# Mixer query, key and retention transposes moved from TensorE and PSUM to 16-bit half-word DMA transposes through reused SBUF buffers

A Trainium2 kernel in raw Bass, reviewed for correctness before it was run.

## The reference

~~~python
import math
import jax, jax.numpy as jnp
from jax import lax
import numpy as np
D_MODEL = 1024
BATCH = 1
SEQ = 256
DEPTH = 2
D_MIX = D_MODEL
DIFF_HEADS = 4
DIFF_QK_DIM = D_MIX // 16
DIFF_V_DIM = 2 * DIFF_QK_DIM
RET_HEADS = 4
RET_K_DIM = D_MIX // 16
RET_V_DIM = D_MIX // 8
D_FF = ((8 * D_MODEL // 3 + 255) // 256) * 256
Q_BLOCK = 128
RET_CHUNK = 128
NORM_EPS = 1e-6
HALF_STEP = 0.5
LAMBDA_INIT_STD = 0.1
DIFF_QK_W = DIFF_HEADS * 2 * DIFF_QK_DIM
DIFF_V_W = DIFF_HEADS * DIFF_V_DIM
RET_QK_W = RET_HEADS * RET_K_DIM
RET_V_W = RET_HEADS * RET_V_DIM
IN_COLS = 2 * DIFF_QK_W + DIFF_V_W + 2 * RET_QK_W + 2 * RET_V_W
OUT_ROWS = DIFF_V_W + RET_V_W
kernel_name = 'hymba_diffattn_retention_macaron'
def rmsnorm(x, g):
    xf = x.astype(jnp.float32)
    y = xf * lax.rsqrt(jnp.mean(xf * xf, axis=-1, keepdims=True) + NORM_EPS)
    return (y * g.astype(jnp.float32)).astype(x.dtype)
def head_rms(x):
    return x * lax.rsqrt(jnp.mean(x * x, axis=-1, keepdims=True) + NORM_EPS)
def swiglu(x, w_gate, w_up, w_down):
    return (jax.nn.silu(x @ w_gate) * (x @ w_up)) @ w_down
def alibi_slopes(n_heads):
    return jnp.asarray(2.0 ** (-8.0 * np.arange(1, n_heads + 1) / n_heads), dtype=jnp.float32)
def retention_log_decay(n_heads):
    return jnp.asarray(np.log(1.0 - 2.0 ** (-5.0 - np.arange(n_heads))), dtype=jnp.float32)
def diff_heads(t, B, S):
    return jnp.transpose(t.reshape(B, S, DIFF_HEADS, 2, DIFF_QK_DIM), (0, 2, 3, 1, 4))
def diff_attention(q, k, v, lam, lam_init, subln_g):
    B, H, _, S, d = q.shape
    dv = v.shape[-1]
    nb = S // Q_BLOCK
    scale = d ** -0.5
    slopes = alibi_slopes(H)
    key_pos = jnp.arange(S)
    q_blocks = jnp.moveaxis(q.reshape(B, H, 2, nb, Q_BLOCK, d), 3, 0)
    g = subln_g.astype(jnp.float32)
    def block(args):
        idx, qb = args
        q_pos = idx * Q_BLOCK + jnp.arange(Q_BLOCK)
        dist = (q_pos[:, None] - key_pos[None, :]).astype(jnp.float32)
        bias = -slopes[:, None, None] * dist
        s = jnp.einsum('bhcqd,bhckd->bhcqk', qb, k).astype(jnp.float32) * scale + bias[None, :, None]
        s = jnp.where(dist >= 0, s, -jnp.inf)
        p = jax.nn.softmax(s, axis=-1)
        probs = p[:, :, 0] - lam * p[:, :, 1]
        o = jnp.einsum('bhqk,bhkv->bhqv', probs.astype(v.dtype), v).astype(jnp.float32)
        return head_rms(o) * g * (1.0 - lam_init)
    out = lax.map(block, (jnp.arange(nb), q_blocks))
    return jnp.transpose(out, (1, 0, 3, 2, 4)).reshape(B, S, H * dv)
def retention(q, k, v):
    B, S, H, dk = q.shape
    dv = v.shape[-1]
    C = RET_CHUNK
    N = S // C
    lg = retention_log_decay(H)
    q = q.reshape(B, N, C, H, dk)
    k = k.reshape(B, N, C, H, dk) * (dk ** -0.5)
    v = v.reshape(B, N, C, H, dv)
    pos = jnp.arange(C, dtype=jnp.float32)
    rel = pos[:, None] - pos[None, :]
    intra = jnp.where(rel >= 0, jnp.exp(lg[:, None, None] * rel), 0.0)
    scores = jnp.einsum('bnihd,bnjhd->bnhij', q, k) * intra
    inner = jnp.einsum('bnhij,bnjhv->bnihv', scores, v)
    tail = jnp.exp(lg[:, None] * (C - 1.0 - pos))
    kv = jnp.einsum('bnjhd,bnjhv,hj->nbhdv', k, v, tail)
    chunk_decay = jnp.exp(lg * C)[None, :, None, None]
    def step(state, kv_n):
        return state * chunk_decay + kv_n, state
    _, prev = lax.scan(step, jnp.zeros(kv.shape[1:], kv.dtype), kv)
    head = jnp.exp(lg[:, None] * (pos + 1.0))
    cross = jnp.einsum('bnihd,nbhdv,hi->bnihv', q, prev, head)
    o = (inner + cross).astype(jnp.float32)
    return head_rms(o).reshape(B, S, H * dv)
def setup_inputs(seed: int = 0) -> dict:
    key = jax.random.key(seed)
    ks = jax.random.split(key, 20)
    f32 = jnp.float32
    def normal(k, shape, scale):
        return jax.random.normal(k, shape, f32) * scale
    def gain(k, shape):
        return 1.0 + 0.02 * jax.random.normal(k, shape, f32)
    return {
        'x': normal(ks[0], (BATCH, SEQ, D_MODEL), 1.0),
        'norm_ffn1': gain(ks[1], (DEPTH, D_MODEL)),
        'w1_gate': normal(ks[2], (DEPTH, D_MODEL, D_FF), D_MODEL ** -0.5),
        'w1_up': normal(ks[3], (DEPTH, D_MODEL, D_FF), D_MODEL ** -0.5),
        'w1_down': normal(ks[4], (DEPTH, D_FF, D_MODEL), D_FF ** -0.5),
        'norm_mix': gain(ks[5], (DEPTH, D_MODEL)),
        'w_in': normal(ks[6], (DEPTH, D_MODEL, IN_COLS), D_MODEL ** -0.5),
        'lambda_q1': normal(ks[7], (DEPTH, DIFF_QK_DIM), LAMBDA_INIT_STD),
        'lambda_k1': normal(ks[8], (DEPTH, DIFF_QK_DIM), LAMBDA_INIT_STD),
        'lambda_q2': normal(ks[9], (DEPTH, DIFF_QK_DIM), LAMBDA_INIT_STD),
        'lambda_k2': normal(ks[10], (DEPTH, DIFF_QK_DIM), LAMBDA_INIT_STD),
        'diff_subln': gain(ks[11], (DEPTH, DIFF_V_DIM)),
        'w_out': normal(ks[12], (DEPTH, OUT_ROWS, D_MODEL), OUT_ROWS ** -0.5),
        'norm_ffn2': gain(ks[13], (DEPTH, D_MODEL)),
        'w2_gate': normal(ks[14], (DEPTH, D_MODEL, D_FF), D_MODEL ** -0.5),
        'w2_up': normal(ks[15], (DEPTH, D_MODEL, D_FF), D_MODEL ** -0.5),
        'w2_down': normal(ks[16], (DEPTH, D_FF, D_MODEL), D_FF ** -0.5),
        'norm_final': gain(ks[17], (D_MODEL,)),
    }
def reference(x, norm_ffn1, w1_gate, w1_up, w1_down, norm_mix, w_in, lambda_q1, lambda_k1, lambda_q2, lambda_k2, diff_subln, w_out, norm_ffn2, w2_gate, w2_up, w2_down, norm_final):
    B, S, _ = x.shape
    split_at = np.cumsum([DIFF_QK_W, DIFF_QK_W, DIFF_V_W, RET_QK_W, RET_QK_W, RET_V_W]).tolist()
    for l in range(DEPTH):
        x = x + HALF_STEP * swiglu(rmsnorm(x, norm_ffn1[l]), w1_gate[l], w1_up[l], w1_down[l])
        h = rmsnorm(x, norm_mix[l])
        proj = h @ w_in[l]
        dq, dk, dv, rq, rk, rv, rg = jnp.split(proj, split_at, axis=-1)
        lam_init = 0.8 - 0.6 * math.exp(-0.3 * l)
        lam = (jnp.exp(jnp.sum(lambda_q1[l].astype(jnp.float32) * lambda_k1[l].astype(jnp.float32)))
               - jnp.exp(jnp.sum(lambda_q2[l].astype(jnp.float32) * lambda_k2[l].astype(jnp.float32)))
               + lam_init)
        v_heads = jnp.transpose(dv.reshape(B, S, DIFF_HEADS, DIFF_V_DIM), (0, 2, 1, 3))
        o_diff = diff_attention(diff_heads(dq, B, S), diff_heads(dk, B, S), v_heads, lam, lam_init, diff_subln[l])
        o_ret = retention(rq.reshape(B, S, RET_HEADS, RET_K_DIM),
                          rk.reshape(B, S, RET_HEADS, RET_K_DIM),
                          rv.reshape(B, S, RET_HEADS, RET_V_DIM))
        o_ret = jax.nn.silu(rg.astype(jnp.float32)) * o_ret
        mixed = jnp.concatenate([o_diff, o_ret], axis=-1).astype(x.dtype)
        x = x + mixed @ w_out[l]
        x = x + HALF_STEP * swiglu(rmsnorm(x, norm_ffn2[l]), w2_gate[l], w2_up[l], w2_down[l])
    return rmsnorm(x, norm_final)
_drawn_inputs = setup_inputs
def setup_inputs(seed=0):
    import zlib
    import numpy as np
    out = dict(_drawn_inputs(seed))
    spreads = {}
    factors = {'norm_ffn1': 3.58,
     'lambda_q2': 4.459,
     'diff_subln': 13.26,
     'norm_ffn2': 5.569,
     'norm_final': 8.251}
    for name, (base, spread) in spreads.items():
        noise = np.random.default_rng([zlib.crc32(name.encode()), seed]).standard_normal(out[name].shape)
        drawn = base * np.exp(spread * noise) if base else spread * noise
        out[name] = __import__('jax').numpy.asarray(drawn.astype(out[name].dtype))
    for name, factor in factors.items():
        out[name] = (out[name] * factor).astype(out[name].dtype)
    return out
~~~

## The kernel before

This version passed the check below.

Parts that the change does not touch are left out, as marked.

~~~python
from contextlib import ExitStack
import numpy as np
import concourse.bass as bass
from concourse import mybir
F32 = mybir.dt.float32
F32R = mybir.dt.float32r
BF16 = mybir.dt.bfloat16
U16 = mybir.dt.uint16
ALU = mybir.AluOpType
ACT = mybir.ActivationFunctionType
P = 128
D, SEQ, DEPTH = 1024, 256, 2
TT = SEQ // P
KT = D // P
F = ((8 * D // 3 + 255) // 256) * 256
CH = 256
STEPS = F // CH
HEADS = 4
QK = D // 16
V = 2 * QK
EPS = 1e-6
MASKED = -3.0e38
SCALE = QK ** -0.5
PIECE = 2048
RAW, SLOTS = 3, 6
AHEAD = 2
FFN_PIECES = 3 * STEPS
PROJ = 6
MIX_PIECES = 2 * (PROJ - 1) + 4 + 4
MIX0 = FFN_PIECES
FFN2 = MIX0 + MIX_PIECES
LP = FFN2 + FFN_PIECES
assert LP % SLOTS == 0 and STEPS % 2 == 1
LOOPED = (STEPS - 3) // 2
W0 = 2 * (PROJ - 1) + 4
SLOPES = [2.0 ** (-8.0 * (h + 1) / HEADS) for h in range(HEADS)]
LOG_DECAY = [float(np.log(1.0 - 2.0 ** (-5.0 - h))) for h in range(HEADS)]
LAM_INIT = [0.8 - 0.6 * float(np.exp(-0.3 * l)) for l in range(DEPTH)]
def build(nc, x_in, norm_ffn1, w1_gate, w1_up, w1_down, norm_mix, w_in, lam_q1, lam_k1, lam_q2, lam_k2,
          subln, w_out, norm_ffn2, w2_gate, w2_up, w2_down, norm_final, out):
    ctx = ExitStack()
    with ctx:
        def sb(name, shape, dt=F32):
            return ctx.enter_context(nc.sbuf_tensor(name, shape, dt))
        def sem(name):
            return ctx.enter_context(nc.semaphore(name))
# ... lines 47 to 57 left out
        silu_g = hid[:, 0:512].rearrange("p (t n) -> p t n", t=TT)
        hidden = hid[:, 512:1024].rearrange("p (t n) -> p t n", t=TT)
        dv = sb("dv", [P, TT, 512])
        rqk = sb("rqk", [P, TT, 512])
        rv = sb("rv", [P, TT, 512])
        gate = sb("gate", [P, TT, 512])
        qT = sb("qT", [P, HEADS, SEQ])
        kT = sb("kT", [P, HEADS, SEQ])
        rT = sb("rT", [P, 4, SEQ])
        bias8 = sb("bias8", [P, HEADS, SEQ])
        decay = sb("decay", [P, HEADS, SEQ])
        ident = sb("ident", [P, P])
        halves = kT[:, 0:2, :].rearrange("p a n -> p (a n)").bitcast(U16).rearrange("p (t h n) -> p t h n", t=TT, h=2)
        halvesT = kT[:, 2:4, :].rearrange("p a n -> p (a n)").bitcast(U16).rearrange("p (t h n) -> p t h n", t=TT, h=2)
        hidT = qT[:, 2:4, :]
        lams = qT[:, 0:2, :].rearrange("p a (b n) -> p (a b) n", b=2)
        gsub2 = sb("gsub2", [P, DEPTH, V])
        gsub = sb("gsub", [P, V])
        st = sb("st", [P, 64])
        ssq, rstd, tmp = st[:, 0:2], st[:, 2:4], st[:, 4:8]
        neg_half = st[:, 8:12]
        lam_dot, lam_exp, neg_init, neg_lam = st[:, 12:16], st[:, 16:20], st[:, 20:22], st[:, 22:23]
        mx, nmx, sums, rec = (st[:, a:a + 8] for a in (24, 32, 40, 48))
        hn = sb("hn", [P, 48])
        h_ssq, h_tmp, h_rstd = hn[:, 0:16], hn[:, 16:32], hn[:, 32:48]
        junk = rT[:, :, :].rearrange("p a n -> p (a n)")
        dq_dk = wide
        gain_rows = rv[0:3 * DEPTH * KT, 0, 0:P]
        gain = gate[:, :, :].rearrange("p t n -> p (t n)")
        def z(h, c, a, b):
            o = ((h % 2) * 2 + c) * 384
# ... lines 89 to 95 left out
        acc = [ctx.enter_context(nc.psum_tensor(f"acc{i}", [P, 512], F32)) for i in range(4)]
        gu = [ctx.enter_context(nc.psum_tensor(f"gu{i}", [P, 512], F32)) for i in range(2)]
        tp = [ctx.enter_context(nc.psum_tensor(f"tp{i}", [P, 512], F32)) for i in range(2)]
# ... lines 99 to 104 left out
        lam_loaded, gain_loaded, out_stored = (sem(n) for n in ("lam_loaded", "gain_loaded", "out_stored"))
        consts_made, pool_steps, decay_exp, lam_steps, lam_exped = (sem(n) for n in ("consts_made", "pool_steps", "decay_exp", "lam_steps", "lam_exped"))
        hi_done = sem("hi_done")
        lo_done = sem("lo_done")
        slot_free = sem("slot_free")
        acc_ready, x_new, xg_done, sq_done, rstd_done, xT_psum, xT_hi_done, xT_lo_done = (
            sem(n) for n in ("acc_ready", "x_new", "xg_done", "sq_done", "rstd_done", "xT_psum", "xT_hi_done", "xT_lo_done"))
        rstd_tmp, normed = sem("rstd_tmp"), sem("normed")
        gu_ready, silu_done, hidden_done, hT_psum, hT_hi_done, hT_lo_done = (
            sem(n) for n in ("gu_ready", "silu_done", "hidden_done", "hT_psum", "hT_hi_done", "hT_lo_done"))
        pool_seen, halves_seen = sem("pool_seen"), sem("halves_seen")
        halvesT_loaded = [sem(f"halvesT_loaded{i}") for i in range(TT)]
        halves_done, hidT_done, dT_hi_done, dT_lo_done = (sem(n) for n in ("halves_done", "hidT_done", "dT_hi_done", "dT_lo_done"))
        proj_ready, proj_read = sem("proj_ready"), sem("proj_read")
        qkT_psum, qkT_done = sem("qkT_psum"), sem("qkT_done")
        scores_ready, max_done, negmax_done, exp_done, rec_steps, probs_part, probs_done = (
            sem(n) for n in ("scores_ready", "max_done", "negmax_done", "exp_done", "rec_steps", "probs_part", "probs_done"))
        probsT_psum, probsT_done, pv_ready, o_sq_done, o_rstd_done, o_done = (
            sem(n) for n in ("probsT_psum", "probsT_done", "pv_ready", "o_sq_done", "o_rstd_done", "o_done"))
        ret_ready, retT_done, ro_ready, ro_sq_done, ro_rstd_done, ro_done = (
            sem(n) for n in ("ret_ready", "retT_done", "ro_ready", "ro_sq_done", "ro_rstd_done", "ro_done"))
        head_tmp = sem("head_tmp")
        mT_psum, mT_hi_done, mT_lo_done = sem("mT_psum"), sem("mT_hi_done"), sem("mT_lo_done")
        layer_vals, scores_seen = sem("layer_vals"), sem("scores_seen")
        block = ctx.enter_context(nc.Block())
        PHASES = 3
        @block.sync
        def _(sp):
            sp.sem_inc(lo_done, RAW)
            sp.dma_start(x[:, 0, :], x_in[0, 0:P, :]).then_inc(x_loaded[0], 16)
            def load(layer, it, pos, srcs, n=PIECE):
                sp.wait_ge(lo_done, LP * layer + SLOTS * it + pos + 1)
                dst = raw[:, pos % RAW, 0:n]
                for half, src in enumerate(srcs):
                    if len(srcs[0].shape) == 3 and srcs[0].shape[1] == 4:
                        d = dst.rearrange("p (k g n) -> p k g n", k=4, g=2)[:, :, half, :]
                    else:
                        d = dst[:, half * n // 2:(half + 1) * n // 2]
                        if len(src.shape) == 3:
                            d = d.rearrange("p (k n) -> p k n", k=src.shape[1])
                    sp.dma_start(d, src).then_inc(raw_loaded[pos % RAW], 16)
            def ffn(layer, base, wg, wu, wd):
                def load_gu(it, pos, j):
# ... lines 148 to 151 left out
                def load_first():
                    for pos in range(AHEAD):
                        sp.wait_ge(lo_done, LP * layer + pos + 1)
                        for part, loaded in enumerate((half_loaded, raw_loaded)):
                            dst = raw[:, pos, part * 1024:(part + 1) * 1024].rearrange("p (k g n) -> p k g n", k=2, g=2)
                            for g, w in enumerate((wg, wu)):
                                rows = slice(pos * 512 + part * 256, pos * 512 + (part + 1) * 256)
                                sp.dma_start(dst[:, :, g, :], w[layer, rows, 0:CH].rearrange("(k p) n -> p k n", p=P)).then_inc(loaded[pos], 16)
                def load_down(it, pos, j):
                    load(layer, it, base + pos, [wd[layer, bass.ds(j * CH + k * P, P), :] for k in range(2)])
# ... lines 162 to 195 left out
        def _(pool):
            def entry(q, tt):
                pool.wait_ge(sq_done, TT * q + tt + 1)
                nc.gpsimd.tensor_scalar(tmp[:, tt:tt + 1], ssq[:, tt:tt + 1], 1.0 / D, EPS, ALU.mult, ALU.add).then_inc(rstd_tmp, 1)
                pool.wait_ge(rstd_tmp, TT * q + tt + 1)
                nc.gpsimd.tensor_tensor(rstd[:, tt:tt + 1], tmp[:, tt:tt + 1], neg_half[:, 0:1], ALU.pow).then_inc(rstd_done, 1)
            def head_factor(layer, i, when, count, done):
                fs = slice(4 * i, 4 * i + 4)
                pool.wait_ge(when, count)
                nc.gpsimd.tensor_scalar(h_tmp[:, fs], h_ssq[:, fs], 1.0 / V, EPS, ALU.mult, ALU.add).then_inc(head_tmp, 1)
                pool.wait_ge(head_tmp, 4 * layer + i + 1)
                nc.gpsimd.tensor_tensor(h_rstd[:, fs], h_tmp[:, fs], neg_half, ALU.pow).then_inc(done, 1)
            def turn_out(d, e, tt):
                pool.wait_ge(hidden_done, e + 1)
                pool.sem_inc(pool_seen, 1)
                nc.gpsimd.tensor_copy(halves[:, tt, :, :], hidden[:, tt, :].bitcast(U16).rearrange("p (n h) -> p h n", h=2)).then_inc(halves_done, 1)
            def turn_back(d, tt):
                pool.wait_ge(halvesT_loaded[tt], 8 * (d - tt) + 16)
                pool.sem_inc(pool_seen, 1)
                nc.gpsimd.tensor_copy(hidT[:, tt, :].bitcast(U16).rearrange("p (n h) -> p h n", h=2), halvesT[:, tt, :, :]).then_inc(hidT_done, 1)
            def step(d, e, again=True):
                for tt in range(TT):
                    turn_out(d + tt, e + tt, tt)
                for tt in range(TT):
                    if again:
                        pool.wait_ge(dT_lo_done, d + tt - 1)
                    turn_back(d + tt, tt)
            def ffn(layer, f):
# ... lines 224 to 227 left out
                with pool.Fori(1 if i else 5, STEPS - 1) as s_:
                    step(2 * s_ + d0, 2 * s_ + e0)
            nc.gpsimd.memset(ident[:, :], 0.0).then_inc(pool_steps, 1)
            nc.gpsimd.memset(neg_half, -0.5).then_inc(pool_steps, 1)
            pool.wait_ge(pool_steps, 2)
            nc.gpsimd.affine_select(out=ident[:, :], in_=ident[:, :], compare_op=ALU.not_equal, fill=1.0, base=0,
                                    pattern=[[-1, P]], channel_multiplier=1).then_inc(consts_made, 1)
            nc.gpsimd.iota(decay[:, :, :], pattern=[[0, HEADS], [1, SEQ]], base=0, channel_multiplier=-1,
                           allow_small_or_imprecise_dtypes=True).then_inc(pool_steps, 1)
            for l in range(DEPTH):
                nc.gpsimd.memset(neg_init[:, l:l + 1], -LAM_INIT[l]).then_inc(pool_steps, 1)
            nc.gpsimd.iota(bias8[:, :, :], pattern=[[0, HEADS], [-1, SEQ]], base=P, channel_multiplier=1,
                           allow_small_or_imprecise_dtypes=True).then_inc(pool_steps, 1)
            pool.wait_ge(pool_steps, 4 + DEPTH)
            for h in range(HEADS):
                nc.gpsimd.tensor_scalar(bias8[:, h, :], bias8[:, h, :], -SLOPES[h] / SCALE, None, ALU.mult).then_inc(pool_steps, 1)
            pool.wait_ge(pool_steps, 4 + HEADS + DEPTH)
            nc.gpsimd.affine_select(out=bias8[:, :, :], in_=bias8[:, :, :], compare_op=ALU.is_ge, fill=MASKED, base=P,
                                    pattern=[[0, HEADS], [-1, SEQ]], channel_multiplier=1).then_inc(consts_made, 1)
            for tt in range(TT):
                entry(0, tt)
            step(0, 0, False)
            pool.wait_ge(decay_exp, HEADS)
            nc.gpsimd.tensor_scalar(decay[:, :, :], decay[:, :, :], SCALE, None, ALU.mult).then_inc(pool_steps, 1)
            step(2, 2)
            pool.wait_ge(pool_steps, 5 + HEADS + DEPTH)
            nc.gpsimd.affine_select(out=decay[:, :, :], in_=decay[:, :, :], compare_op=ALU.is_ge, fill=0.0, base=0,
                                    pattern=[[0, HEADS], [1, SEQ]], channel_multiplier=-1).then_inc(consts_made, 1)
            step(4, 4)
            for i, lam in enumerate((lam_q1, lam_k1, lam_q2, lam_k2)):
                pool.dma_start(lams[:, i, :], lam.rearrange("l n -> (l n)").partition_broadcast(P)).then_inc(lam_loaded, 16)
            pool.dma_start(gsub2[:, :, :].rearrange("p l n -> p (l n)"),
                           subln.rearrange("l n -> (l n)").partition_broadcast(P)).then_inc(lam_loaded, 16)
            step(6, 6)
            step(8, 8)
            pool.wait_ge(lam_loaded, 16 * 5)
            pairs = lams.rearrange("p (m b) (l n) -> p m b l n", b=2, l=DEPTH)
            dots = pairs[:, :, 0, :, :]
            nc.gpsimd.tensor_tensor(dots, dots, pairs[:, :, 1, :, :], ALU.mult).then_inc(lam_sums, 1)
            for i in range(6):
                n = QK >> (i + 1)
                dst = dots[:, :, :, 0:n] if n > 1 else lam_dot.rearrange("p (l m n) -> p m l n", m=2, n=1)
                pool.wait_ge(lam_sums, i + 1)
                nc.gpsimd.tensor_tensor(dst, dots[:, :, :, 0:n], dots[:, :, :, n:2 * n], ALU.add).then_inc(lam_sums, 1)
            for l in range(DEPTH):
                nc.gpsimd.tensor_scalar(gsub2[:, l, :], gsub2[:, l, :], 1.0 - LAM_INIT[l], None, ALU.mult).then_inc(lam_sums, 1)
            def mixer_and_ffn2_entry(layer):
                for tt in range(TT):
                    entry(3 * layer + 1, tt)
                for pair in range(2):
                    head_factor(layer, pair, o_sq_done, 2 * layer + pair + 1, o_rstd_done)
                for tt in range(TT):
                    head_factor(layer, 2 + tt, ro_sq_done, 2 * layer + tt + 1, ro_rstd_done)
                for tt in range(TT):
                    entry(3 * layer + 2, tt)
            for layer in range(DEPTH):
                if layer:
                    for tt in range(TT):
                        entry(3 * layer, tt)
                ffn(layer, 0)
                mixer_and_ffn2_entry(layer)
                if layer == DEPTH - 1:
                    pool.wait_ge(ro_done, TT * DEPTH)
                    pool.dma_start(gain, norm_final[:].partition_broadcast(P)).then_inc(gain_loaded, 16)
                ffn(layer, 1)
            for tt in range(TT):
                entry(3 * DEPTH, tt)
        @block.scalar
        def _(act):
# ... lines 297 to 334 left out
            def ffn(layer, f, base):
                i = 2 * layer + f
                s0, d0 = STEPS * i, 2 * (STEPS - 1) * i
                def silu(s_, tt, it, pos):
# ... lines 339 to 342 left out
                    nc.scalar.activation(silu_g[:, tt, :], gu[tt][:, 0:CH], ACT.Silu, scale=rstd[:, tt:tt + 1]).then_inc(silu_done, 1)
                def turn(d, tt):
                    act.wait_ge(halves_done, d + 1)
                    act.sem_inc(halves_seen, 1)
                    act.dma_start(halvesT[:, tt, :, :].rearrange("p h (k n) -> p (h k) n", k=2),
                                  halves[:, tt, :, :].rearrange("p h n -> p (h n)"), transpose=True).then_inc(halvesT_loaded[tt], 16)
                def turned_hi(d, par, tt):
                    act.wait_ge(hidT_done, d + 1)
                    nc.scalar.activation(aT_hi[:, 2 * par:2 * par + 2, tt * P:(tt + 1) * P],
                                         hidT[:, tt, :].rearrange("p (k n) -> p k n", k=2), ACT.Copy).then_inc(dT_hi_done, 1)
                def last_hi(par, tt):
                    act.wait_ge(hT_psum, 2 * i + tt + 1)
                    nc.scalar.activation(aT_hi[:, 2 * par:2 * par + 2, tt * P:(tt + 1) * P],
                                         tp[tt][:, 0:CH].rearrange("p (k n) -> p k n", k=2), ACT.Copy).then_inc(hT_hi_done, 1)
                def step(s_, d, par, it, pos, nxt):
                    silu(s_, 0, it, pos)
# ... lines 359 to 390 left out
                last_step(s0 + STEPS - 1, 0, 0, FFN_PIECES - 3, last_lots)
            def head_squares(n, src, done):
                dst, half = h_ssq[:, 4 * n:4 * n + 4], n % 2
                for i in range(4):
                    ins = nc.scalar.activation(junk[:, (4 * half + i) * P:(4 * half + i + 1) * P], src[:, i * P:(i + 1) * P], ACT.Square, accum_out=dst[:, i:i + 1])
                ins.then_inc(done, 1)
            def mixer(layer):
                def read_proj(c, tt, dst, func=ACT.Copy):
                    if tt == 0:
                        act.wait_ge(proj_ready, PROJ * layer + c + 1)
                    else:
                        act.wait_ge(slot_free, SLOTS + LP * layer + MIX0 + (2 * c + 2 if c < PROJ - 1 else W0))
                    nc.scalar.activation(dst, gu[tt][:, :], func, scale=rstd[:, tt:tt + 1]).then_inc(proj_read, 1)
                def exps(h):
                    act.wait_ge(negmax_done, HEADS * layer + h + 1)
                    for t, (a, b) in enumerate(((0, 256), (256, 384))):
                        for c in range(2):
                            i = (h % 2) * 4 + 2 * t + c
                            ins = nc.scalar.activation(z(h, c, a, b), z(h, c, a, b), ACT.Exp, bias=nmx[:, i:i + 1],
                                                       accum_out=sums[:, i:i + 1])
                    ins.then_inc(exp_done, 1)
                def read_probsT(h):
                    act.wait_ge(probsT_psum, HEADS * layer + h + 1)
                    nc.scalar.activation(probsT(h, 0, 384), tp[h % 2][:, 0:384], ACT.Copy).then_inc(probsT_done, 1)
                def mixed_hi(n, dst, src):
                    act.wait_ge(mT_psum, 4 * layer + n + 1)
                    nc.scalar.activation(dst, src[:, :].rearrange("p (k n) -> p k n", k=4), ACT.Copy).then_inc(mT_hi_done, 1)
                def prep(pos, n=PIECE):
                    split_hi(layer, MIX0 + pos, 0, n)
                act.wait_ge(rstd_done, TT * (3 * layer + 1) + TT)
                prep(2)
                for c, dst in enumerate((dq_dk[:, :, 0:512], dq_dk[:, :, 512:1024], dv[:, :, :])):
                    for tt in range(TT):
                        prep(2 * c + 3 + tt)
                        read_proj(c, tt, dst[:, tt, :])
                act.wait_ge(lam_sums, 7)
                own = bass.ds(2 * layer, 2)
                nc.scalar.activation(lam_exp[:, own], lam_dot[:, own], ACT.Exp).then_inc(lam_exped, 1)
                for tt in range(TT):
                    prep(9 + tt, PIECE if tt == 0 else PIECE // 2)
                    exps(tt)
                    read_proj(3, tt, rqk[:, tt, :])
                read_probsT(0)
                read_probsT(1)
                for tt in range(TT):
                    prep(11 + tt, PIECE // 2)
                    read_proj(4, tt, rv[:, tt, :])
                    exps(2 + tt)
                prep(13, PIECE // 2)
                act.wait_ge(pv_ready, 2 * layer + 1)
                head_squares(0, gu[1], o_sq_done)
                read_probsT(2)
                read_probsT(3)
                prep(14)
                read_proj(5, 0, gate[:, 0, :], ACT.Silu)
                act.wait_ge(pv_ready, 2 * layer + 2)
                head_squares(1, acc[0], o_sq_done)
# ... lines 448 to 489 left out
        def _(dve):
# ... lines 491 to 507 left out
            def ahead_after(layer, f, some):
                if f == 0:
                    ahead(layer, MIX0, some)
                else:
                    if layer < DEPTH - 1:
                        ahead(layer, LP, some)
            def lo_of(dst, src, hi, done):
                nc.vector.tensor_tensor(dst, src, hi.bitcast(F32), ALU.subtract).then_inc(done, 1)
            def residual(q, tt, factor, used):
                for half in range(2):
# ... lines 518 to 524 left out
            def xT_parts(q, tt, col):
                def of(t, half):
                    return t[:, tt, half * 512:(half + 1) * 512].rearrange("p (k n) -> p k n", k=4)
                for half in range(2):
                    dve.wait_ge(xT_psum, 4 * q + 2 * tt + half + 1)
                    g = gT[:, bass.ds(col + 4 * half, 4)].unsqueeze(2).broadcast_to([P, 4, P])
                    nc.vector.tensor_tensor(of(wide, half), tp[half][:, :].rearrange("p (k n) -> p k n", k=4), g, ALU.mult).then_inc(xg_done, 1)
                for half in range(2):
                    dve.wait_ge(xT_hi_done, 4 * q + 2 * tt + half + 1)
# ... lines 534 to 539 left out
            def ffn(layer, f, base):
# ... lines 541 to 553 left out
                def last_lo(par, tt):
                    dve.wait_ge(hT_hi_done, 2 * i + tt + 1)
                    ks = slice(2 * par, 2 * par + 2)
                    lo_of(aT_lo[:, ks, tt * P:(tt + 1) * P], tp[tt][:, 0:CH].rearrange("p (k n) -> p k n", k=2),
                          aT_hi[:, ks, tt * P:(tt + 1) * P], hT_lo_done)
                def step(e, d, par, it, nxt, guard=True):
                    hide(e, 0, d - 1 if guard else None)
                    nxt(0)
# ... lines 562 to 580 left out
                        ahead_after(layer, f, [1])
                split_lo(layer, base + 2)
                step(e0, d0, 0, 0, pieces(0, 3, 4, None), False)
                step(e0 + 2, d0 + 2, 1, 0, pieces(0, 5, 6, 7))
                with dve.Fori(0, LOOPED) as it:
                    for u in range(2):
                        p_ = 8 + 3 * u
                        step(e0 + 4 * it + 4 + 2 * u, d0 + 4 * it + 4 + 2 * u, u, it, pieces(it, p_, p_ + 1, p_ + 2))
                last_step(e0 + 2 * (STEPS - 1), d0 + 2 * (STEPS - 1), 0, last_lots)
            def mixer(layer):
                def prep(pos, n=PIECE):
                    split_lo(layer, MIX0 + pos, 0, n)
                def read_qkT(n, dst):
                    dve.wait_ge(qkT_psum, 6 * layer + n + 1)
                    nc.vector.tensor_copy(dst, tp[n % 2][:, :].rearrange("p (k n) -> p k n", k=4)).then_inc(qkT_done, 1)
                def biased_max(h):
                    dve.wait_ge(scores_ready, HEADS * layer + h + 1)
                    dve.sem_inc(scores_seen, 1)
                    dve.wait_ge(consts_made, 3)
                    for t, (a, b) in enumerate(((0, 256), (256, 384))):
                        for c in range(2):
                            i = (h % 2) * 4 + 2 * t + c
                            nc.vector.tensor_tensor_reduce(
                                out=z(h, c, a, b), in0=acc[2 * (h % 2) + c][:, a:b], in1=bias8[:, h, SEQ - (b - a):SEQ],
                                scale=SCALE, scalar=MASKED, op0=ALU.add, op1=ALU.max,
                                accum_out=mx[:, i:i + 1]).then_inc(max_done, 1)
                    hs = slice((h % 2) * 4, (h % 2) * 4 + 4)
                    dve.wait_ge(max_done, 4 * (HEADS * layer + h + 1))
                    nc.vector.tensor_scalar(nmx[:, hs], mx[:, hs], -1.0, None, ALU.mult).then_inc(negmax_done, 1)
                def probs(h):
                    hs = slice((h % 2) * 4, (h % 2) * 4 + 4)
                    g = HEADS * layer + h
                    dve.wait_ge(exp_done, g + 1)
                    nc.vector.reciprocal(rec[:, hs], sums[:, hs]).then_inc(rec_steps, 1)
                    dve.wait_ge(rec_steps, 2 * g + 1)
                    odd = rec[:, (h % 2) * 4 + 1:(h % 2) * 4 + 4:2]
                    nc.vector.tensor_scalar(odd, odd, neg_lam, None, ALU.mult).then_inc(rec_steps, 1)
                    for t, (a, b) in enumerate(((0, 256), (256, 384))):
                        i = (h % 2) * 4 + 2 * t
                        nc.vector.tensor_scalar(z(h, 0, a, b), z(h, 0, a, b), rec[:, i:i + 1], None, ALU.mult).then_inc(probs_part, 1)
                    dve.wait_ge(rec_steps, 2 * g + 2)
                    for t, (a, b) in enumerate(((0, 256), (256, 384))):
                        i = (h % 2) * 4 + 2 * t + 1
                        dve.wait_ge(probs_part, 2 * g + t + 1)
                        nc.vector.scalar_tensor_tensor(z(h, 0, a, b), z(h, 1, a, b), rec[:, i:i + 1], z(h, 0, a, b),
                                                       ALU.mult, ALU.add).then_inc(probs_done, 1)
                def diff_norm(pair, src):
                    dve.wait_ge(o_rstd_done, 2 * layer + pair + 1)
                    for t in range(TT):
                        for hh in range(2):
                            i = 2 * t + hh
                            ins = nc.vector.scalar_tensor_tensor(
                                dv[:, t, (2 * pair + hh) * V:(2 * pair + hh + 1) * V], src[:, i * V:(i + 1) * V],
                                h_rstd[:, 4 * pair + i:4 * pair + i + 1], gsub[:, :], ALU.mult, ALU.mult)
                    ins.then_inc(o_done, 1)
                def mixed_lo(n, dst, hi, src):
                    dve.wait_ge(mT_hi_done, 4 * layer + n + 1)
                    lo_of(dst, src[:, :].rearrange("p (k n) -> p k n", k=4), hi, mT_lo_done)
                for n in (2, 3, 4):
                    prep(n)
                for n, t in enumerate((qT, qT, kT, kT)):
                    prep(5 + n)
                    read_qkT(n, t[:, :, (n % 2) * P:(n % 2 + 1) * P])
                biased_max(0)
                biased_max(1)
                dve.wait_ge(lam_exped, layer + 1)
                nc.vector.tensor_tensor(neg_lam, lam_exp[:, bass.ds(2 * layer + 1, 1)], lam_exp[:, bass.ds(2 * layer, 1)],
                                        ALU.subtract).then_inc(layer_vals, 1)
                dve.wait_ge(layer_vals, 3 * layer + 2)
                nc.vector.tensor_tensor(neg_lam, neg_lam, neg_init[:, bass.ds(layer, 1)], ALU.add).then_inc(layer_vals, 1)
                dve.wait_ge(layer_vals, 3 * layer + 3)
                for tt in range(TT):
                    prep(9 + tt, PIECE if tt == 0 else PIECE // 2)
                    probs(tt)
                for h in (2, 3):
                    dve.wait_ge(probsT_psum, HEADS * layer + h - 1)
                    biased_max(h)
                prep(11, PIECE // 2)
                for tt in range(TT):
                    read_qkT(4 + tt, rT[:, :, tt * P:(tt + 1) * P])
                probs(2)
                prep(12, PIECE // 2)
                probs(3)
                for h in range(HEADS):
                    dve.wait_ge(ret_ready, HEADS * layer + h + 1)
                    nc.vector.tensor_tensor(retT(h, 0, SEQ), acc[h][:, 0:SEQ], decay[:, h, :], ALU.mult)
                    nc.vector.tensor_tensor(retT(h, SEQ, 384), acc[h][:, SEQ:384], decay[:, h, 0:P], ALU.mult).then_inc(retT_done, 1)
                prep(13, PIECE // 2)
                diff_norm(0, gu[1])
                prep(14)
                diff_norm(1, acc[0])
                for tt in range(TT):
# ... lines 673 to 675 left out
                for tt in range(TT):
                    dve.wait_ge(ro_rstd_done, 2 * layer + tt + 1)
                    dve.wait_ge(proj_read, 2 * PROJ * layer + 2 * PROJ - 1 + tt)
                    for h in range(HEADS):
                        vs = slice(h * V, (h + 1) * V)
# ... lines 681 to 688 left out
            dve.wait_ge(gT_psum, 1)
            nc.vector.tensor_copy(gT[:, :], gu[0][:, 0:3 * DEPTH * KT]).then_inc(gT_done, 1)
            dve.wait_ge(x_loaded[0], 16)
            dve.sem_inc(x_new, 2)
# ... lines 693 to 698 left out
            for layer in range(DEPTH):
                ffn(layer, 0, 0)
                dve.wait_ge(lam_sums, 7 + DEPTH)
                nc.vector.tensor_copy(gsub[:, :], gsub2[:, bass.ds(layer, 1), :].rearrange("p l n -> p (l n)")).then_inc(layer_vals, 1)
                enter(3 * layer + 1, DEPTH * KT + KT * layer, 0.5, LP * layer + MIX0)
                mixer(layer)
# ... lines 705 to 709 left out
            for tt in range(TT):
                residual(q, tt, 0.5, LP * DEPTH)
                for half in range(2):
                    cols = slice(half * 512, (half + 1) * 512)
                    dve.wait_ge(gain_loaded, 16)
                    dve.wait_ge(x_new, 4 * q + 2 * tt + half + 1)
                    nc.vector.tensor_tensor(wide[:, tt, cols], x[:, tt, cols], gain[:, cols], ALU.mult).then_inc(xg_done, 1)
            for tt in range(TT):
                dve.wait_ge(rstd_done, TT * q + tt + 1)
                dve.wait_ge(xg_done, 4 * q + 2 * tt + 2)
                for half in range(2):
                    cols = slice(half * 512, (half + 1) * 512)
                    nc.vector.tensor_scalar(x[:, tt, cols], wide[:, tt, cols], rstd[:, tt:tt + 1], None, ALU.mult).then_inc(normed, 1)
        @block.tensor
        def _(pe):
# ... lines 725 to 778 left out
            def ffn(layer, f, base):
                i = 2 * layer + f
                e0, d0 = 2 * STEPS * i, 2 * (STEPS - 1) * i
                q = 3 * layer + 2 * f
                def up(e, it, pos, tt, hook=None, guard=True, entry=None):
                    if guard:
                        pe.wait_ge(hidden_done, e - 1)
# ... lines 786 to 822 left out
            def mixer(layer):
                q = 3 * layer + 1
                n_read = 2 * PROJ * layer
                def block_of(c, tt, hook=None):
                    if c:
                        pe.wait_ge(proj_read, n_read + 2 * c - 1 + tt)
                    project(layer, 0, tt, MIX0 + 2 * c, 2 if c < PROJ - 1 else 4, proj_ready, hook, None if c else q)
                def transposes(dst, srcs, done):
                    for i, src in enumerate(srcs):
                        ins = nc.tensor.transpose(dst[:, i * P:(i + 1) * P], src, ident[:, :])
                    ins.then_inc(done, 1)
                def four(src):
                    return [src[:, i * P:(i + 1) * P] for i in range(4)]
                def scores(h):
# ... lines 837 to 842 left out
                def transpose_probs(h):
                    pe.wait_ge(probs_done, 2 * (HEADS * layer + h) + 2)
                    transposes(tp[h % 2], [z(h, 0, i * P, (i + 1) * P) for i in range(3)], probsT_psum)
                def causal(dst, done):
                    for cols, pairs in dst:
                        for i, (blk, vt) in enumerate(pairs):
                            ins = nc.tensor.matmul(cols, blk, vt, start=i == 0, stop=i == len(pairs) - 1)
                    ins.then_inc(done, 1)
                def diff_out(pair, bank):
                    todo = []
                    for t in range(TT):
                        for hh in range(2):
                            h = 2 * pair + hh
                            vs = slice(h * V, (h + 1) * V)
                            pairs = [(probsT(h, 256, 384), dv[:, 0, vs])] if t == 0 else \
                                [(probsT(h, 0, 128), dv[:, 0, vs]), (probsT(h, 128, 256), dv[:, 1, vs])]
                            todo.append((bank[:, (2 * t + hh) * V:(2 * t + hh + 1) * V], pairs))
                    causal(todo, pv_ready)
                def qk_T(c, tt):
                    pe.wait_ge(proj_read, n_read + 2 * c - 1 + tt)
                    if c == 2:
                        pe.wait_ge(qkT_done, 6 * layer + tt + 1)
                    transposes(tp[tt], four(dq_dk[:, tt, (c - 1) * 512:c * 512]), qkT_psum)
                block_of(0, 0, lambda: enter_T(q, 1))
                block_of(0, 1)
                for c in (1, 2):
                    for tt in range(TT):
                        block_of(c, tt, lambda: qk_T(c, tt))
                pe.wait_ge(qkT_done, 6 * layer + 4)
                scores(0)
                scores(1)
                block_of(3, 0)
                block_of(3, 1)
                transpose_probs(0)
                transpose_probs(1)
                for h in (2, 3):
                    pe.wait_ge(negmax_done, HEADS * layer + h - 1)
                    scores(h)
                block_of(4, 0)
                for tt in range(TT):
                    pe.wait_ge(proj_read, n_read + 7 + tt)
                    pe.wait_ge(probsT_done, HEADS * layer + tt + 1)
                    transposes(tp[tt], four(rqk[:, tt, :]), qkT_psum)
                block_of(4, 1)
                pe.wait_ge(qkT_done, 6 * layer + 6)
                pe.wait_ge(negmax_done, HEADS * layer + 4)
                for h in range(HEADS):
                    rows = slice((h % 2) * QK, (h % 2 + 1) * QK)
                    nc.tensor.matmul(acc[h][:, 0:SEQ], rT[rows, 2 + h // 2, 0:P], rT[rows, h // 2, :], start=True, stop=True)
                    nc.tensor.matmul(acc[h][:, SEQ:384], rT[rows, 2 + h // 2, P:SEQ], rT[rows, h // 2, P:SEQ],
                                     start=True, stop=True).then_inc(ret_ready, 1)
                pe.wait_ge(proj_read, n_read + 10)
                diff_out(0, gu[1])
                transpose_probs(2)
                transpose_probs(3)
                block_of(5, 0)
                pe.wait_ge(probsT_done, HEADS * layer + 4)
                pe.wait_ge(retT_done, HEADS * layer + 4)
                diff_out(1, acc[0])
                for t in range(TT):
                    todo = []
                    for h in range(HEADS):
                        vs = slice(h * V, (h + 1) * V)
                        pairs = [(retT(h, 0, 128), rv[:, 0, vs])] if t == 0 else \
                            [(retT(h, 128, 256), rv[:, 0, vs]), (retT(h, 256, 384), rv[:, 1, vs])]
                        todo.append((tp[t][:, vs], pairs))
                    causal(todo, ro_ready)
                pe.wait_ge(o_done, 2 * layer + 1)
# ... lines 911 to 942 left out
_INS = ['x', 'norm_ffn1', 'w1_gate', 'w1_up', 'w1_down', 'norm_mix', 'w_in', 'lambda_q1', 'lambda_k1', 'lambda_q2',
        'lambda_k2', 'diff_subln', 'w_out', 'norm_ffn2', 'w2_gate', 'w2_up', 'w2_down', 'norm_final']
def kernel(**inputs):
# ... lines 946 to 951 left out
    for name in _INS:
        a = _np.ascontiguousarray(inputs[name])
        arrays[f"in_{name}_dram"] = a
        args.append(nc.dram_tensor(f"in_{name}_dram", a.shape, _mybir.dt.from_np(a.dtype), kind="ExternalInput").ap())
    out = nc.dram_tensor("out_0_dram", (1, 256, 1024), _mybir.dt.float32, kind="ExternalOutput").ap()
# ... lines 957 to 960 left out
~~~

## The change

The mixer's q, k and retention q/k blocks were transposed by TensorE into `tp` and copied out by VectorE. This version takes that work off both engines. GpSimd splits each fp32 word into two 16-bit planes, the ScalarE queue issues DMA transposes of the planes, and GpSimd joins them again into `qT`, `kT` and `rT`. Staging space comes from `rv`, `gate`, `hid` and `rqk`, which are taken to be idle at those points, and the new semaphores `qk_halves_done` and `qkT_loaded` link the stages.

~~~diff
--- before.py
+++ after.py
@@ -69,8 +69,15 @@
         ident = sb("ident", [P, P])
         halves = kT[:, 0:2, :].rearrange("p a n -> p (a n)").bitcast(U16).rearrange("p (t h n) -> p t h n", t=TT, h=2)
         halvesT = kT[:, 2:4, :].rearrange("p a n -> p (a n)").bitcast(U16).rearrange("p (t h n) -> p t h n", t=TT, h=2)
         hidT = qT[:, 2:4, :]
+        def half_words(t):
+            return t.bitcast(U16).rearrange("p (t h n) -> p t h n", t=TT, h=2)
+        def flat(t):
+            return t[:, :, :].rearrange("p t n -> p (t n)")
+        q_halves, q_halvesT = half_words(flat(rv)), half_words(flat(gate))
+        k_halves, k_halvesT = half_words(hid[:, :]), half_words(flat(rqk))
+        r_halves, r_halvesT = k_halves, q_halvesT
         lams = qT[:, 0:2, :].rearrange("p a (b n) -> p (a b) n", b=2)
         gsub2 = sb("gsub2", [P, DEPTH, V])
         gsub = sb("gsub", [P, V])
         st = sb("st", [P, 64])
@@ -115,9 +122,10 @@
         pool_seen, halves_seen = sem("pool_seen"), sem("halves_seen")
         halvesT_loaded = [sem(f"halvesT_loaded{i}") for i in range(TT)]
         halves_done, hidT_done, dT_hi_done, dT_lo_done = (sem(n) for n in ("halves_done", "hidT_done", "dT_hi_done", "dT_lo_done"))
         proj_ready, proj_read = sem("proj_ready"), sem("proj_read")
-        qkT_psum, qkT_done = sem("qkT_psum"), sem("qkT_done")
+        qk_halves_done, qkT_done = sem("qk_halves_done"), sem("qkT_done")
+        qkT_loaded = [sem(f"qkT_loaded{i}") for i in range(TT)]
         scores_ready, max_done, negmax_done, exp_done, rec_steps, probs_part, probs_done = (
             sem(n) for n in ("scores_ready", "max_done", "negmax_done", "exp_done", "rec_steps", "probs_part", "probs_done"))
         probsT_psum, probsT_done, pv_ready, o_sq_done, o_rstd_done, o_done = (
             sem(n) for n in ("probsT_psum", "probsT_done", "pv_ready", "o_sq_done", "o_rstd_done", "o_done"))
@@ -270,11 +278,30 @@
                 pool.wait_ge(lam_sums, i + 1)
                 nc.gpsimd.tensor_tensor(dst, dots[:, :, :, 0:n], dots[:, :, :, n:2 * n], ALU.add).then_inc(lam_sums, 1)
             for l in range(DEPTH):
                 nc.gpsimd.tensor_scalar(gsub2[:, l, :], gsub2[:, l, :], 1.0 - LAM_INIT[l], None, ALU.mult).then_inc(lam_sums, 1)
+            def qk_out(layer, c, n, tt, src, dst):
+                pool.wait_ge(proj_read, 2 * PROJ * layer + 2 * c + tt + 1)
+                nc.gpsimd.tensor_copy(dst[:, tt, :, :], src[:, tt, :].bitcast(U16).rearrange("p (n h) -> p h n", h=2)).then_inc(qk_halves_done, 1)
+            def qk_back(layer, n, tt, src, dst):
+                pool.wait_ge(qkT_loaded[tt], 16 * (3 * layer + n + 1))
+                nc.gpsimd.tensor_copy(dst[:, :, tt * P:(tt + 1) * P].bitcast(U16).rearrange("p k (n h) -> p h k n", h=2),
+                                      src[:, tt, :, :].rearrange("p h (k n) -> p h k n", k=4)).then_inc(qkT_done, 1)
             def mixer_and_ffn2_entry(layer):
                 for tt in range(TT):
                     entry(3 * layer + 1, tt)
+                for tt in range(TT):
+                    qk_out(layer, 0, 0, tt, dq_dk[:, :, 0:512], q_halves)
+                for tt in range(TT):
+                    qk_out(layer, 1, 1, tt, dq_dk[:, :, 512:1024], k_halves)
+                for tt in range(TT):
+                    qk_back(layer, 0, tt, q_halvesT, qT)
+                for tt in range(TT):
+                    qk_back(layer, 1, tt, k_halvesT, kT)
+                for tt in range(TT):
+                    qk_out(layer, 3, 2, tt, rqk, r_halves)
+                for tt in range(TT):
+                    qk_back(layer, 2, tt, r_halvesT, rT)
                 for pair in range(2):
                     head_factor(layer, pair, o_sq_done, 2 * layer + pair + 1, o_rstd_done)
                 for tt in range(TT):
                     head_factor(layer, 2 + tt, ro_sq_done, 2 * layer + tt + 1, ro_rstd_done)
@@ -416,22 +443,38 @@
                     act.wait_ge(mT_psum, 4 * layer + n + 1)
                     nc.scalar.activation(dst, src[:, :].rearrange("p (k n) -> p k n", k=4), ACT.Copy).then_inc(mT_hi_done, 1)
                 def prep(pos, n=PIECE):
                     split_hi(layer, MIX0 + pos, 0, n)
+                def turn(i, tt, src, dst):
+                    act.wait_ge(qk_halves_done, 6 * layer + 2 * i + tt + 1)
+                    act.sem_inc(halves_seen, 1)
+                    act.dma_start(dst[:, tt, :, :].rearrange("p h (k n) -> p (h k) n", k=4),
+                                  src[:, tt, :, :].rearrange("p h n -> p (h n)"), transpose=True).then_inc(qkT_loaded[tt], 16)
                 act.wait_ge(rstd_done, TT * (3 * layer + 1) + TT)
                 prep(2)
                 for c, dst in enumerate((dq_dk[:, :, 0:512], dq_dk[:, :, 512:1024], dv[:, :, :])):
                     for tt in range(TT):
                         prep(2 * c + 3 + tt)
+                        if (c, tt) == (0, 1):
+                            turn(0, 0, q_halves, q_halvesT)
+                        if (c, tt) == (1, 0):
+                            turn(0, 1, q_halves, q_halvesT)
+                        if (c, tt) == (1, 1):
+                            turn(1, 0, k_halves, k_halvesT)
+                        if (c, tt) == (2, 0):
+                            turn(1, 1, k_halves, k_halvesT)
                         read_proj(c, tt, dst[:, tt, :])
                 act.wait_ge(lam_sums, 7)
                 own = bass.ds(2 * layer, 2)
                 nc.scalar.activation(lam_exp[:, own], lam_dot[:, own], ACT.Exp).then_inc(lam_exped, 1)
                 for tt in range(TT):
                     prep(9 + tt, PIECE if tt == 0 else PIECE // 2)
                     exps(tt)
+                    if tt:
+                        turn(2, 0, r_halves, r_halvesT)
                     read_proj(3, tt, rqk[:, tt, :])
                 read_probsT(0)
+                turn(2, 1, r_halves, r_halvesT)
                 read_probsT(1)
                 for tt in range(TT):
                     prep(11 + tt, PIECE // 2)
                     read_proj(4, tt, rv[:, tt, :])
@@ -589,11 +632,8 @@
                 last_step(e0 + 2 * (STEPS - 1), d0 + 2 * (STEPS - 1), 0, last_lots)
             def mixer(layer):
                 def prep(pos, n=PIECE):
                     split_lo(layer, MIX0 + pos, 0, n)
-                def read_qkT(n, dst):
-                    dve.wait_ge(qkT_psum, 6 * layer + n + 1)
-                    nc.vector.tensor_copy(dst, tp[n % 2][:, :].rearrange("p (k n) -> p k n", k=4)).then_inc(qkT_done, 1)
                 def biased_max(h):
                     dve.wait_ge(scores_ready, HEADS * layer + h + 1)
                     dve.sem_inc(scores_seen, 1)
                     dve.wait_ge(consts_made, 3)
@@ -635,13 +675,10 @@
                     ins.then_inc(o_done, 1)
                 def mixed_lo(n, dst, hi, src):
                     dve.wait_ge(mT_hi_done, 4 * layer + n + 1)
                     lo_of(dst, src[:, :].rearrange("p (k n) -> p k n", k=4), hi, mT_lo_done)
-                for n in (2, 3, 4):
+                for n in range(2, 9):
                     prep(n)
-                for n, t in enumerate((qT, qT, kT, kT)):
-                    prep(5 + n)
-                    read_qkT(n, t[:, :, (n % 2) * P:(n % 2 + 1) * P])
                 biased_max(0)
                 biased_max(1)
                 dve.wait_ge(lam_exped, layer + 1)
                 nc.vector.tensor_tensor(neg_lam, lam_exp[:, bass.ds(2 * layer + 1, 1)], lam_exp[:, bass.ds(2 * layer, 1)],
@@ -655,10 +692,8 @@
                 for h in (2, 3):
                     dve.wait_ge(probsT_psum, HEADS * layer + h - 1)
                     biased_max(h)
                 prep(11, PIECE // 2)
-                for tt in range(TT):
-                    read_qkT(4 + tt, rT[:, :, tt * P:(tt + 1) * P])
                 probs(2)
                 prep(12, PIECE // 2)
                 probs(3)
                 for h in range(HEADS):
@@ -857,18 +892,13 @@
                             pairs = [(probsT(h, 256, 384), dv[:, 0, vs])] if t == 0 else \
                                 [(probsT(h, 0, 128), dv[:, 0, vs]), (probsT(h, 128, 256), dv[:, 1, vs])]
                             todo.append((bank[:, (2 * t + hh) * V:(2 * t + hh + 1) * V], pairs))
                     causal(todo, pv_ready)
-                def qk_T(c, tt):
-                    pe.wait_ge(proj_read, n_read + 2 * c - 1 + tt)
-                    if c == 2:
-                        pe.wait_ge(qkT_done, 6 * layer + tt + 1)
-                    transposes(tp[tt], four(dq_dk[:, tt, (c - 1) * 512:c * 512]), qkT_psum)
                 block_of(0, 0, lambda: enter_T(q, 1))
                 block_of(0, 1)
                 for c in (1, 2):
                     for tt in range(TT):
-                        block_of(c, tt, lambda: qk_T(c, tt))
+                        block_of(c, tt)
                 pe.wait_ge(qkT_done, 6 * layer + 4)
                 scores(0)
                 scores(1)
                 block_of(3, 0)
@@ -878,12 +908,8 @@
                 for h in (2, 3):
                     pe.wait_ge(negmax_done, HEADS * layer + h - 1)
                     scores(h)
                 block_of(4, 0)
-                for tt in range(TT):
-                    pe.wait_ge(proj_read, n_read + 7 + tt)
-                    pe.wait_ge(probsT_done, HEADS * layer + tt + 1)
-                    transposes(tp[tt], four(rqk[:, tt, :]), qkT_psum)
                 block_of(4, 1)
                 pe.wait_ge(qkT_done, 6 * layer + 6)
                 pe.wait_ge(negmax_done, HEADS * layer + 4)
                 for h in range(HEADS):
@@ -891,8 +917,9 @@
                     nc.tensor.matmul(acc[h][:, 0:SEQ], rT[rows, 2 + h // 2, 0:P], rT[rows, h // 2, :], start=True, stop=True)
                     nc.tensor.matmul(acc[h][:, SEQ:384], rT[rows, 2 + h // 2, P:SEQ], rT[rows, h // 2, P:SEQ],
                                      start=True, stop=True).then_inc(ret_ready, 1)
                 pe.wait_ge(proj_read, n_read + 10)
+                pe.wait_ge(probsT_done, HEADS * layer + 2)
                 diff_out(0, gu[1])
                 transpose_probs(2)
                 transpose_probs(3)
                 block_of(5, 0)
~~~

## The check

The check is the build for the chip, then a run in the instruction-level simulator with its race detector on. The run must end, and the outputs must be finite and agree with the reference within bounds. The ways it can end:

A. it passes
B. a data race: two accesses to the same memory (SBUF, PSUM or DRAM) that nothing orders, a PSUM bank conflict among them
C. a semaphore race: a wait that different increments can meet, or an increment or clear that is not ordered with a wait and can change what the wait sees
D. deadlock or hang: instructions wait on each other for ever, whether the build finds the cycle, the simulator stops, or the run times out
E. NaN or inf turns up in an output or on the way
F. wrong values: finite, but they differ from the reference by more than the check allows
G. a read of memory that was never written or still holds another tile's data, or an access out of bounds
H. the build refuses the kernel: no space, an operand or instruction that the hardware rules do not allow, or a check of the builder such as low-precision accumulation
I. the chip stops the program with an error

## The review, before the run

**Semaphore `qkT_loaded` (highest risk).** There is one per `tt`, and three DMAs per layer raise each by 16. The reader is `pool.wait_ge(qkT_loaded[tt], 16 * (3 * layer + n + 1))`. This is sound only if transpose n has finished before transpose n+1 with the same `tt` is issued.

Layer 0, `tt` = 0:
- ACT issues `turn(0, 0, ...)` before `read_proj(0, 1)`.
- ACT issues `turn(1, 0, ...)` before `read_proj(1, 1)`, after `qk_halves_done >= 3`. That count comes from GpSimd's `qk_out(layer, 1, 1, 0)`, which waits only on `proj_read >= 3`.
- GpSimd runs all four `qk_out` calls for q and k before its first `qk_back`.
- The last of these waits on `proj_read >= 4`, so `turn(1, 0)` is always issued before GpSimd waits for `qkT_loaded[0] >= 16`.

Nothing on ACT, PE or GpSimd requires `turn(0, 0)` to have landed before `turn(1, 0)` starts. Both can therefore be in flight, and 16 can be reached by either one or by a mixture. The Trainium skill's DMA page says that completion is not FIFO per issuing engine, and that two in-flight DMAs sharing a semaphore can satisfy the earlier threshold too soon. `tt` = 1 has the same overlap.

The older code avoids this. `halvesT_loaded[tt]` has one DMA in flight, because `turn_back` precedes the next `turn_out`. `load_first` uses separate `half_loaded` and `raw_loaded`. `lam_loaded` is waited only at its total. The thresholds for n=1 and n=2 are safe, because `turn(2, ...)` follows PE's `qkT_done >= 6 * layer + 4`.

**`hid` as `r_halves` (second risk).** `turn(2, 0)` may still be reading `hid` when ACT runs `read_probsT(0)`. If the omitted `probsT` helper lives in `hid`, that is a data race. The definition is not shown. The q/k semaphore problem comes earlier in any case.

**Other buffers.**
- `rqk` (`k_halvesT`): `read_proj(3, ...)` overwrites it only after PE's `qkT_done >= 6 * layer + 4`. Safe.
- `rv` (`q_halves`): `read_proj(4, ...)` comes after the same wait. Safe.
- `gate`: the retention transposes follow GpSimd's q `qk_back`, and `read_proj(5, ...)` follows `qkT_done >= 6 * layer + 6`. The final `gain` load waits on `ro_done`. Safe.
- `qT`/`kT` against the FFN aliases `halves`, `hidT` and `lams`: mixer projections depend on the completed FFN, and `lam_sums >= 7 + DEPTH` is waited before `enter`. Safe.
- `rT` against `junk`: ACT's entry squares precede `read_proj`. PE's reads precede `pv_ready`, which gates `head_squares`. Safe.
- `wide`: the visible scores start only after all four GpSimd joins, so GpSimd's reads of `dq_dk` are over before later reuse.

**PSUM.** `tp` loses its q/k/r use. Entry transposes are consumed before `block_of(0, 1)` can finish. The new `probsT_done >= HEADS * layer + 2` wait replaces the one removed with the rqk transposes. It protects `diff_out(0)` and the reuse of `tp` by heads 2 and 3.

**Counts and deadlock.** Each layer has six `qk_halves_done` and six `qkT_done`. The `turn` thresholds are 1 to 6 and the `qk_out` thresholds on `proj_read` are 1–4, 7 and 8, matching ACT's order. Each `turn` sits after the `read_proj` it needs, and GpSimd waits for no softmax result in this stretch. No cycle found.

**Layout and numerics.** The source column is h·512 + k·128 + p. The destination block h·4 + k and the join `p k (n h) -> p h k n` restore `[p, k, n]` as before. 16-bit integers pass through fp32 exactly. The DMA transpose is 2-byte, SBUF to SBUF and on the ACT queue, as in the FFN; only the width grows from 512 to 1024 columns.

**Least trusted place:** the first `qk_back` wait on `qkT_loaded[tt]`, with the q and k transposes sharing it.

A 0.25, B 0.14, C 0.49, D 0.03, E 0.01, F 0.03, G 0.01, H 0.03, I 0.01

Forecast: C.

## The result

The version failed with a semaphore race.

~~~text
SemaphoreRace: Pool (I-823) waits for semaphore $152 qkT_loaded0 >= 16, which can be met by Activation (I-1294) (incremented it to 16) and also by Activation (I-1310) (incremented it to 32): on hardware the wait may pass after either.
~~~

## The repair

A later version passed the same check. Against the failing version:

~~~diff
--- before.py
+++ after.py
@@ -118,19 +118,19 @@
             sem(n) for n in ("acc_ready", "x_new", "xg_done", "sq_done", "rstd_done", "xT_psum", "xT_hi_done", "xT_lo_done"))
         rstd_tmp, normed = sem("rstd_tmp"), sem("normed")
         gu_ready, silu_done, hidden_done, hT_psum, hT_hi_done, hT_lo_done = (
             sem(n) for n in ("gu_ready", "silu_done", "hidden_done", "hT_psum", "hT_hi_done", "hT_lo_done"))
         pool_seen, halves_seen = sem("pool_seen"), sem("halves_seen")
         halvesT_loaded = [sem(f"halvesT_loaded{i}") for i in range(TT)]
         halves_done, hidT_done, dT_hi_done, dT_lo_done = (sem(n) for n in ("halves_done", "hidT_done", "dT_hi_done", "dT_lo_done"))
         proj_ready, proj_read = sem("proj_ready"), sem("proj_read")
         qk_halves_done, qkT_done = sem("qk_halves_done"), sem("qkT_done")
-        qkT_loaded = [sem(f"qkT_loaded{i}") for i in range(TT)]
+        qkT_loaded = [[sem(f"{n}T_loaded{i}") for i in range(TT)] for n in "qkr"]
         scores_ready, max_done, negmax_done, exp_done, rec_steps, probs_part, probs_done = (
             sem(n) for n in ("scores_ready", "max_done", "negmax_done", "exp_done", "rec_steps", "probs_part", "probs_done"))
         probsT_psum, probsT_done, pv_ready, o_sq_done, o_rstd_done, o_done = (
             sem(n) for n in ("probsT_psum", "probsT_done", "pv_ready", "o_sq_done", "o_rstd_done", "o_done"))
         ret_ready, retT_done, ro_ready, ro_sq_done, ro_rstd_done, ro_done = (
             sem(n) for n in ("ret_ready", "retT_done", "ro_ready", "ro_sq_done", "ro_rstd_done", "ro_done"))
         head_tmp = sem("head_tmp")
         mT_psum, mT_hi_done, mT_lo_done = sem("mT_psum"), sem("mT_hi_done"), sem("mT_lo_done")
         layer_vals, scores_seen = sem("layer_vals"), sem("scores_seen")
@@ -277,19 +277,19 @@
                 dst = dots[:, :, :, 0:n] if n > 1 else lam_dot.rearrange("p (l m n) -> p m l n", m=2, n=1)
                 pool.wait_ge(lam_sums, i + 1)
                 nc.gpsimd.tensor_tensor(dst, dots[:, :, :, 0:n], dots[:, :, :, n:2 * n], ALU.add).then_inc(lam_sums, 1)
             for l in range(DEPTH):
                 nc.gpsimd.tensor_scalar(gsub2[:, l, :], gsub2[:, l, :], 1.0 - LAM_INIT[l], None, ALU.mult).then_inc(lam_sums, 1)
             def qk_out(layer, c, n, tt, src, dst):
                 pool.wait_ge(proj_read, 2 * PROJ * layer + 2 * c + tt + 1)
                 nc.gpsimd.tensor_copy(dst[:, tt, :, :], src[:, tt, :].bitcast(U16).rearrange("p (n h) -> p h n", h=2)).then_inc(qk_halves_done, 1)
             def qk_back(layer, n, tt, src, dst):
-                pool.wait_ge(qkT_loaded[tt], 16 * (3 * layer + n + 1))
+                pool.wait_ge(qkT_loaded[n][tt], 16 * layer + 16)
                 nc.gpsimd.tensor_copy(dst[:, :, tt * P:(tt + 1) * P].bitcast(U16).rearrange("p k (n h) -> p h k n", h=2),
                                       src[:, tt, :, :].rearrange("p h (k n) -> p h k n", k=4)).then_inc(qkT_done, 1)
             def mixer_and_ffn2_entry(layer):
                 for tt in range(TT):
                     entry(3 * layer + 1, tt)
                 for tt in range(TT):
                     qk_out(layer, 0, 0, tt, dq_dk[:, :, 0:512], q_halves)
                 for tt in range(TT):
                     qk_out(layer, 1, 1, tt, dq_dk[:, :, 512:1024], k_halves)
@@ -442,19 +442,19 @@
                 def mixed_hi(n, dst, src):
                     act.wait_ge(mT_psum, 4 * layer + n + 1)
                     nc.scalar.activation(dst, src[:, :].rearrange("p (k n) -> p k n", k=4), ACT.Copy).then_inc(mT_hi_done, 1)
                 def prep(pos, n=PIECE):
                     split_hi(layer, MIX0 + pos, 0, n)
                 def turn(i, tt, src, dst):
                     act.wait_ge(qk_halves_done, 6 * layer + 2 * i + tt + 1)
                     act.sem_inc(halves_seen, 1)
                     act.dma_start(dst[:, tt, :, :].rearrange("p h (k n) -> p (h k) n", k=4),
-                                  src[:, tt, :, :].rearrange("p h n -> p (h n)"), transpose=True).then_inc(qkT_loaded[tt], 16)
+                                  src[:, tt, :, :].rearrange("p h n -> p (h n)"), transpose=True).then_inc(qkT_loaded[i][tt], 16)
                 act.wait_ge(rstd_done, TT * (3 * layer + 1) + TT)
                 prep(2)
                 for c, dst in enumerate((dq_dk[:, :, 0:512], dq_dk[:, :, 512:1024], dv[:, :, :])):
                     for tt in range(TT):
                         prep(2 * c + 3 + tt)
                         if (c, tt) == (0, 1):
                             turn(0, 0, q_halves, q_halvesT)
                         if (c, tt) == (1, 0):
                             turn(0, 1, q_halves, q_halvesT)
~~~

## Why

**The fault.** Each `qkT_loaded[tt]` serves three transposes per layer: q, k and the retention block. `turn` raises it by 16 each time with `.then_inc(qkT_loaded[tt], 16)`. `qk_back` tells them apart only by count: `pool.wait_ge(qkT_loaded[tt], 16 * (3 * layer + n + 1))`. The count meant for the q transpose shows that it has landed only if the k transpose on the same semaphore is held back until then. Nothing holds it back here, so the q and k transposes of one `tt` can overlap.

**Order of events, layer 0, `tt` = 0.**

1. GpSimd runs four `qk_out` copies (q, q, k, k) before its first `qk_back`.
2. ACT issues `turn(0, 0, q_halves, q_halvesT)` at `(c, tt) == (0, 1)`, once `qk_halves_done >= 1`.
3. ACT issues `turn(1, 0, k_halves, k_halvesT)` at `(1, 1)`, once `qk_halves_done >= 3`. It waits for no `qkT_loaded` value and no `qkT_done`.
4. Only after that does ACT issue `read_proj(1, 1)`, which brings `proj_read` to 4.
5. The fourth `qk_out` waits for `2 * 1 + 1 + 1 = 4` on `proj_read`. GpSimd therefore reaches its first `qk_back` only after both transposes have been issued.
6. That `qk_back` waits for `16 * (0 + 0 + 1) = 16`.

Nothing makes all 16 increments of the q transpose land before the first increment of the k transpose. The message reports this: the Pool wait for `qkT_loaded0 >= 16` can be met by the Activation instruction that brings the count to 16 and by the one that brings it to 32. By the counts, these are the q and k transposes of `tt` = 0. The wait is for the q data, and `qk_back` then reads `q_halvesT`.

The same shape exists for `tt` = 1, where `turn(1, 1)` itself waits only for `qk_halves_done >= 4`. It exists again in layer 1, where the q threshold is 64 and the two transposes bring 64 and 80. The message names only the first case.

By counting, the later thresholds within a layer are not exposed. The value 32 needs the full increments of both q and k. The retention transpose cannot come early: it follows `read_proj(3, 0)`, hence `block_of(3, 0)`, which PE places after `pe.wait_ge(qkT_done, 6 * layer + 4)`.

**The repair.** It makes three edits, and all three belong to the cure:

- `qkT_loaded` becomes a list of lists, one semaphore for each of q, k and r and each `tt`.
- `turn` increments `qkT_loaded[i][tt]`.
- `qk_back` waits for `qkT_loaded[n][tt]` at `16 * layer + 16`.

Each semaphore now receives one DMA per layer. The next DMA on it belongs to the following layer. PE cannot get past `pe.wait_ge(qkT_done, 6 * layer + 6)` until all six `qk_back` copies of the current layer are done, so only one DMA per semaphore is in flight. Each wait on these semaphores can be met by one instruction only.

This is a cure and does not merely silence the check: the wait now proves that the intended buffer has landed. The repaired version passed the same check.

An alternative would keep the shared semaphore and have GpSimd consume q before ACT issues the k transpose of that `tt`. That costs overlap and is not run.

**Not settled.** The run stopped at the semaphore check, so no wrong value was observed. How many DMA engines each transpose uses, and how often k increments would arrive before q has landed, is not shown.

## On a chip

It could do harm on a chip: the wait could pass while part of the q transpose is still in flight, and `qk_back` would then build `qT` from stale halves in `q_halvesT`. This rests on the Trainium skill's DMA page, which says that two in-flight DMAs sharing a semaphore can satisfy the earlier threshold early and reports stale reads from this on trn2. This kernel was not run on a chip, and the page's observation does not name transposes.

## The review in hindsight

The review forecast C and named the wait that the tool reported, and the pair of transposes and the layer that the counts in the message point to. The deciding step was to place the two engines side by side: "The last of these waits on `proj_read >= 4`, so `turn(1, 0)` is always issued before GpSimd waits for `qkT_loaded[0] >= 16`." That showed that both DMAs have been issued whenever this wait is reached. It then looked for anything that requires `turn(0, 0)` to have landed before `turn(1, 0)` starts and found nothing.

The contrast with `halvesT_loaded[tt]`, where `turn_back` comes before the next `turn_out`, also held: the existing use of the pattern passed, and there only one DMA per semaphore is in flight.

The second risk, `hid` as `r_halves` against `probsT`, was left open because the definition is omitted. The repair did not touch it and passed, so the check finds no race there.

## What to carry to other kernels

When one semaphore counts several DMAs, list for each wait every DMA that may be issued before the wait passes. If two can be in flight, a threshold below their total does not show that either has landed. Issuing them in order from one queue does not help, since the Trainium skill's DMA page says completion is not FIFO per issuing engine. Give each in-flight transfer its own semaphore, or wait only at the total of those that share one, and check this again whenever a pattern that alternates issue and consume is changed to issue several transfers ahead.
